# A change to a kernel

A Trainium2 kernel in raw Bass. Each change is traced through the code before it is run; then its result is given, and at the end why.

## The inputs

From the reference program:

~~~python
D_MODEL = 1024
BATCH = 1
SEQ = 512
DEPTH = 2
DEC_BATCH = 8
DEC_SEQ = 4
PAST_LEN = 1024
PAGE_SIZE = 128
N_META = 16
MLA_HEADS = 16
Q_LORA = 256
KV_LORA = 256
QK_NOPE = 64
QK_ROPE = 32
V_HEAD = 64
MLA_SCALE = (QK_NOPE + QK_ROPE) ** -0.5
ROPE_BASE = 10000.0
Q_BLOCK = 128
GLA_HEADS = 4
GLA_DK = D_MODEL // 2 // GLA_HEADS
GLA_DV = D_MODEL // GLA_HEADS
GLA_SCALE = GLA_DK ** -0.5
GATE_RANK = 16
GATE_TAU = 16.0
CHUNK = 64
D_FF = 4 * D_MODEL
EPS = 1e-6
N_MLA_LAYERS = (DEPTH + 1) // 2
N_GLA_LAYERS = DEPTH // 2
kernel_name = 'hybrid_mla_gla_decoder_step'
~~~

The reference program's inputs, by name, type and shape:

~~~text
x_prompt: float32 [1, 512, 1024]
x_sample: float32 [8, 4, 1024]
cache_ckv: float32 [1, 80, 128, 256]
cache_kpe: float32 [1, 80, 128, 32]
state_gla: float32 [1, 8, 4, 128, 256]
page_table: int32 [8, 8]
meta_tokens: float32 [16, 1024]
norm_pre_mix: float32 [2, 1024]
norm_post_mix: float32 [2, 1024]
norm_pre_mlp: float32 [2, 1024]
norm_post_mlp: float32 [2, 1024]
mla_w_in: float32 [1, 1024, 544]
mla_q_norm: float32 [1, 256]
mla_w_uq: float32 [1, 256, 1536]
mla_kv_norm: float32 [1, 256]
mla_w_uk: float32 [1, 256, 16, 64]
mla_w_uv: float32 [1, 256, 16, 64]
mla_w_o: float32 [1, 1024, 1024]
gla_w_in: float32 [1, 1024, 3088]
gla_w_gate: float32 [1, 16, 512]
gla_b_gate: float32 [1, 512]
gla_norm: float32 [1, 256]
gla_w_o: float32 [1, 1024, 1024]
mlp_w_up: float32 [2, 1024, 4096]
mlp_w_down: float32 [2, 4096, 1024]
~~~

## The kernel

This version passes the check below. Parts that the changes do not touch are left out, as marked.

~~~python
from contextlib import ExitStack
import numpy as np
import concourse.bass as bass
from concourse import mybir
F32 = mybir.dt.float32
F32R = mybir.dt.float32r
BF16 = mybir.dt.bfloat16
I32 = mybir.dt.int32
ALU = mybir.AluOpType
ACT = mybir.ActivationFunctionType
AX_X = mybir.AxisListType.X
AX_XY = mybir.AxisListType.XY
P = 128
D = 1024
DC = D // P
META, SEQ, NB, NS = 16, 512, 8, 4
NP = META + SEQ
NSAM = NB * NS
T = NP + NSAM
HALF = T // 2
FF = 4 * D
HEADS, NOPE, ROPE, VH = 16, 64, 32, 64
QH = NOPE + ROPE
LORA = 256
LC = LORA // P
PAGE = 128
PAGES = 8
PAST = PAGE * PAGES
SCALE = QH ** -0.5
GH, GK, GV = 4, 128, 256
# ... lines 31 to 35 left out
PAIRS = HEADS // 2
KEYS = [(P * j, min(P, NP - P * j)) for j in range(5)]
UNITS = 9
OUTS = 5
N_UNIT = PAIRS * UNITS
def pieces(p):
    return ("QR0 QR1 RT0 RT1 " if p % 2 == 0 else "").split() + "QN0 QN1 KN0 KN1".split()
PIECE = {(p, t): sum(len(pieces(k)) for k in range(p)) + i for p in range(PAIRS) for i, t in enumerate(pieces(p))}
ACT_PIECE = {t: i for i, t in enumerate(t for t in PIECE if t[1][:2] in ("QR", "KN"))}
DVE_PIECE = {t: i for i, t in enumerate(t for t in PIECE if t[1][:2] in ("RT", "QN"))}
def unit_banks(n):
    p, k = n // UNITS, n % UNITS
    return [(2 * p + k) % 4] if k < 8 else [2 * p % 4, 2 * p % 4 + 1]
def banks_before(n):
    return max([m for m in range(n) if set(unit_banks(m)) & set(unit_banks(n))], default=None)
def piece_at(n):
    p, k = n // UNITS, n % UNITS
    if p + 1 >= PAIRS or k >= 8:
        return None
    todo = pieces(p + 1)
# ... lines 56 to 61 stand in the diff
    return n // UNITS * OUTS + n % UNITS // 2
NGT = 7
TILES = [(0, META)] + [(META + P * i, P) for i in range(SEQ // P)] + [(NP, NSAM)]
NT = len(TILES) - 1
ARRIVAL = (1, 0, NT, 2, 3, 4)
# ... lines 67 to 69 left out
G_MLA_O = G_MLA_IN + 4
G_MLP = [G_MLA_O + 8, 0]
G_GLA_IN = G_MLP[0] + 64
G_GLA_O = G_GLA_IN + 24
G_MLP[1] = G_GLA_O + 8
G_END = G_MLP[1] + 64
G_LAST = [G_MLA_O, G_MLP[0] + 56, G_GLA_O, G_MLP[1] + 56]
# ... lines 77 to 79 left out
DUOS = NB // 2
QF = (LORA + ROPE) // 32
# ... lines 82 to 87 left out
GLA_COL = {f"{kind}{i}": at + P * i for kind, at, n in (("q", 0, GH), ("k", GH * GK, GH), ("v", 2 * GH * GK, DC),
# ... lines 89 to 94 left out
W_OF = {t: G_GLA_IN + i for i, t in enumerate(GLA_BLOCKS)}
R_OF = {t: G_GLA_IN + i for i, t in enumerate(GLA_READ)}
TURN_OF = {t: i for i, t in enumerate(GLA_TURNS)}
def read_at(g):
    if g < G_GLA_IN:
        return g
    if g < G_GLA_O:
        return R_OF[GLA_BLOCKS[g - G_GLA_IN]]
    return g + N_PSEUDO
def pair_at(g):
    if g < G_GLA_IN:
        return g % 2
    if g < G_GLA_O:
        t = GLA_BLOCKS[g - G_GLA_IN]
        return (G_GLA_IN + GLA_PAIRS.index(t)) % 2 if t in GLA_PAIRS else 2
    return (g - len(GLA_BLOCKS) + len(GLA_PAIRS)) % 2
def tokens(layer):
    return META if layer else 0
# ... lines 113 to 118 stand in the diff
C_GTRI = C_ID + P
C_GSAM = C_GTRI + P
C_SCAN = C_GSAM + P
N_GLA_CONST = C_SCAN + T
C_ROT = 0
# ... lines 124 to 132 left out
def constants():
# ... lines 134 to 136 left out
    h = ROPE // 2
    rot = np.zeros((ROPE, ROPE), np.float32)
    rot[h + np.arange(h), np.arange(h)] = -1.0
    rot[np.arange(h), h + np.arange(h)] = 1.0
    pos = np.concatenate([np.arange(NP), np.tile(PAST + np.arange(NS), NB)]).astype(np.float32)
# ... lines 142 to 161 left out
def trunk(nc, x_prompt, x_sample, cache_ckv, cache_kpe, state_gla, page_table, meta_tokens, norm_pre_mix,
# ... lines 163 to 167 left out
    with ctx:
# ... lines 169 to 175 left out
        gain = sb("gain", [P, N_GAIN])
# ... lines 177 to 181 left out
        with ExitStack() as s:
            act_hi = sb_in(s, "act_hi", [P, DC, T], F32R)
            act_lo = sb_in(s, "act_lo", [P, DC, T], F32R)
# ... lines 185 to 199 left out
        with ExitStack() as s:
            rope_tmp, rope_q = [sb_in(s, f"rope{i}", [P, T]) for i in range(2)]
# ... lines 202 to 207 left out
        rstd_post = sb("rstd_post", [P, T])
# ... lines 209 to 216 left out
        with ExitStack() as s:
# ... lines 218 to 222 left out
            with ExitStack() as s2:
                ukT += [sb_in(s2, "ukT1", [P, PAIRS, P])]
                qs = sb_in(s2, "qs", [P, PAIRS, NSAM])
                qrs = sb_in(s2, "qrs", [P, PAIRS // 2, NSAM])
# ... lines 227 to 230 left out
                qT = [sb_in(s2, f"qT{i}", [QH, T]) for i in range(4)]
# ... lines 232 to 260 left out
        with ExitStack() as s:
# ... lines 262 to 266 left out
            sqy = sb_in(s, "sqy", [P, 3, T])
# ... lines 268 to 304 left out
        ps = ctx.enter_context(nc.psum_tensor("ps", [P, 8, 512], F32))
# ... lines 306 to 309 left out
        def last_bank(u, b):
            return 2 * pair_at(G_LAST[u] + b) if b < 7 else 4
        def next_bank(u, b):
            return 2 * pair_at(G_NEXT[u] + b) if b < 2 else 4
        def part(u, h):
            t0 = first_token(POST[u])
            w = (T - t0) // 2
            return slice(t0 + w * h, t0 + w * h + w)
        def width(u):
            return (T - first_token(POST[u])) // 2
# ... lines 320 to 328 left out
        def slot(g):
            return g % 2 if g < G_MLA_O else (g + 2) % SPLIT
# ... lines 331 to 359 left out
        blk_mm = sem("blk_mm")
        blk_read = sem("blk_read")
        squared = sem("squared")
        sq_added = sem("sq_added")
        act_rounded = sem("act_rounded")
        act_ready = sem("act_ready")
        y_normed = sem("y_normed")
        x_updated = sem("x_updated")
        half_mm = sem("half_mm")
        half_read = sem("half_read")
        half_squared = sem("half_squared")
# ... lines 371 to 399 left out
        dve_piece = sem("dve_piece")
        turned_queries = sem("turned_queries")
        piece_mm = sem("piece_mm")
        q_roped = sem("q_roped")
        q_sampled = sem("q_sampled")
        s_mm = sem("s_mm")
# ... lines 406 to 473 left out
        def cols(w, at):
# ... lines 475 to 562 left out
        def _(pool):
# ... lines 564 to 636 left out
            def load_keys(b):
                at = [pool.value_load(pages[0:1, b * PAGES + g:b * PAGES + g + 1], min_val=0,
                                      max_val=cache_ckv.shape[1] - 1) for g in range(PAGES)]
                if b in (2, 3, 7):
                    pool.wait_ge(piece_mm, len(PIECE))
                    pool.wait_ge(q_roped, HEADS)
                    pool.wait_ge(q_sampled, PAIRS + PAIRS // 2)
                elif b in (4, 5, 6):
                    pool.wait_ge(o_split, PAIRS * OUTS)
# ... lines 646 to 656 left out
            pool.wait_ge(x_updated, 16 * 2)
            pool.wait_ge(half_read, 6 * 1 + 3)
            pool.wait_ge(blk_read, read_at(G_GLA_IN))
# ... lines 660 to 690 left out
        def _(act):
            def round_block(g, it=0):
                act.wait_ge(w_loaded[raw_slot(g)], it * (16 * 4 // RAW) + 16 * (g // RAW + 1))
                if g >= SPLIT:
                    act.wait_ge(blk_mm, it * 4 + read_at(g - SPLIT) + 1)
                elif g >= 2:
                    act.wait_ge(blk_mm, g - 1)
                nc.scalar.copy(w_hi[slot(g)][:], w_raw[raw_slot(g)][:]).then_inc(w_rounded, 1)
            def round_x(c, row, t0=0):
                nc.scalar.activation(act_hi[:, c, t0:T], x[:, c, t0:T], ACT.Identity, scale=gain[:, row + c:row + c + 1])\
                    .then_inc(act_rounded, 1)
            def square_y(u, j):
                k = ADDED * POST[u] + j
                cols = slice(first_token(POST[u]), T)
                act.wait_ge(blk_read, read_at(G_LAST[u]) + j + 1)
                if k >= 2:
# ... lines 707 to 717 stand in the diff
                act.wait_ge(norm_root, k)
                nc.scalar.activation(out[:, part(u, h)], std[:, part(u, h)], ACT.Exp, scale=-0.5).then_inc(norm_inverse, 1)
            def post_inverse(u, h):
                act.wait_ge(post_summed, 2 * u + h + 1)
                inverse(4 * u + h + 1, u, h, rstd_post)
            def pre_move(u, h):
                act.wait_ge(part_mm, 2 * u + h + 1)
                act.wait_ge(norm_inverse, 4 * u + h + 1)
                nc.scalar.copy(std[:, part(u, h)], ps[:, 6 + h, 0:width(u)]).then_inc(part_moved, 1)
# ... lines 727 to 734 stand in the diff
            def boundary(u, row):
                g = G_LAST[u] + 5 + SPLIT
# ... lines 737 to 763 stand in the diff
            nc.scalar.preload_act_table_set("sqrt_and_others")
            act.wait_ge(ones_set, 1)
            for i in ARRIVAL:
                n = TILES[i][1]
                act.wait_ge(x_in[i], 16)
                last = nc.scalar.activation(x_sq[0:n, i, :], x_tok[0:n, i, :], ACT.Square, accum_out=ssq[0:n, i:i + 1])
# ... lines 770 to 776 left out
            def square_lat(g):
                act.wait_ge(blk_read, g + 1)
                if g >= LC:
                    act.wait_ge(lat_summed, 1)
                nc.scalar.activation(sq[g % 2][:], lat[:, g, :], ACT.Square).then_inc(lat_squared, 1)
# ... lines 782 to 813 left out
            def place_c(i):
                n = TILES[i][1]
                act.wait_ge(c_turned, i + 1)
                nc.scalar.copy(ctok[0:n, i, :] if i < NT else ctok_s[:], ps[0:n, 4 + i % 2, 0:LORA + ROPE]).then_inc(c_placed, 1)
            def take_piece(p, t):
                a = int(t[2])
                act.wait_ge(piece_mm, PIECE[p, t] + 1)
                if t[:2] == "QR":
                    if p:
                        act.wait_ge(q_roped, 2 * p)
                    nc.scalar.activation(rope_q[:, HALF * a:HALF * a + HALF], ps[:, 7, 0:HALF], ACT.Copy, scale=SCALE)\
                        .then_inc(act_piece, 1)
                else:
                    if p >= 2:
                        act.wait_ge(s_mm, UNITS * (p - 1))
# ... lines 829 to 832 left out
            def exp_scores(n):
# ... lines 834 to 840 left out
                else:
                    w, rows = NP, 64
                    dst = lprob[:]
                    if n >= UNITS:
                        act.wait_ge(p_turned, n - UNITS + 1)
                at = 512 * unit_banks(n)[0]
                nc.scalar.activation(dst, psf[0:rows, at:at + w], ACT.Exp, bias=stat[0:rows, 0, n % 4:n % 4 + 1],
                                     accum_out=stat[0:rows, 1, n % 4:n % 4 + 1]).then_inc(exp_done, 1)
            def place_probs(n):
# ... lines 850 to 860 left out
                else:
                    if n >= UNITS:
                        act.wait_ge(pv_mm, out_of(n - UNITS) + 1)
                    nc.scalar.copy(lprobT[:], ps[:, 4 + n % 2, 0:64 * len(KEYS)].rearrange("p (k n) -> p k n", n=64))\
                        .then_inc(p_placed, 1)
            def round_out(o):
                p, i = o // OUTS, o % OUTS
                t0, n = KEYS[i]
                act.wait_ge(pv_mm, o + 1)
                nc.scalar.copy(act_hi[:, p, t0:t0 + n], ps[:, 6, 0:n]).then_inc(o_rounded, 1)
# ... lines 871 to 886 left out
            for i, (t0, n) in enumerate(KEYS[0:4]):
                act.wait_ge(v_mm, i + 1)
                nc.scalar.copy(v[0:n, i, :].rearrange("p (a n) -> p a n", a=2),
                               ps[0:n, 2 * (i % 2):2 * (i % 2) + 2, :]).then_inc(v_placed, 1)
            act.wait_ge(v_mm, len(KEYS))
            for a in range(4):
# ... lines 893 to 902 stand in the diff
                    take_piece(*piece_at(n))
            def sample_probs(k):
                act.wait_ge(ss_bias, k + 1)
                act.wait_ge(sp_turned, k)
                nc.scalar.activation(sprob[:].rearrange("p (g q i) -> p q g i", g=PAGES, q=4),
# ... lines 908 to 928 left out
            act.wait_ge(pv_mm, PAIRS * OUTS)
# ... lines 930 to 942 left out
            nc.scalar.copy(act_hi[:, :, NP:T], ps[:, 0, 0:DC * NSAM].rearrange("p (c n) -> p c n", c=DC)).then_inc(o_rounded, 1)
# ... lines 944 to 952 left out
            def hidden_high(layer, g, m, r):
                t0 = tokens(layer)
                act.wait_ge(blk_read, g + 1)
                nc.scalar.activation(h_hi[:, bass.ds(m, 1), t0:T], chunk(r[:, t0:T]), ACT.Square).then_inc(h_rounded, 1)
# ... lines 957 to 988 left out
            def gate_log(h):
                act.wait_ge(blk_mm, R_OF[f"G{h}"] + 1)
# ... lines 991 to 1018 left out
            def norm_out(h):
# ... lines 1020 to 1024 left out
                for i in range(6):
                    src = ps[:, 4 + i // 2, GV * (i % 2):GV * (i % 2) + GV] if i < 4 else ps[:, 7, GV * (i - 4):GV * (i - 4) + GV]
                    last = nc.scalar.activation(og_tok[:, i, :], src, ACT.Identity, scale=orstd[:, i:i + 1])
                last.then_inc(og_tok_ready, 1)
            def out_turned(h):
                at = item_at(f"OS{h}")
                act.wait_ge(turn_mm, TURN_OF[f"OS{h}"] + 1)
                for a in range(2):
                    src = psf[:, at + 512 * a:at + 512 * a + 2 * P].rearrange("p (b s) -> p b s", s=32)[:, :, 0:NS]
# ... lines 1034 to 1036 left out
                at = item_at(f"OT{h}")
# ... lines 1038 to 1073 left out
            def gate_silu(k):
                act.wait_ge(blk_read, R_OF[f"r{k}"] + 1)
# ... lines 1076 to 1116 left out
        def _(dve):
            def split_block(g, it=0):
                dve.wait_ge(w_rounded, it * 4 + g + 1)
                nc.vector.tensor_tensor(w_lo[slot(g)][:], w_raw[raw_slot(g)][:], w_hi[slot(g)][:].bitcast(F32),
                                        ALU.subtract).then_inc(w_split, 1)
            def split_x(f, c, row, t0=0):
                dve.wait_ge(act_rounded, 8 * f + c + 1)
                nc.vector.scalar_tensor_tensor(act_lo[:, c, t0:T], x[:, c, t0:T], gain[:, row + c:row + c + 1],
                                               act_hi[:, c, t0:T].bitcast(F32), ALU.mult, ALU.subtract).then_inc(act_ready, 1)
            def last_half(u, h, i):
                b = 5 + i
                if h == 0:
                    dve.wait_ge(half_mm, 6 * u + i + 1)
                else:
                    dve.wait_ge(blk_mm, read_at(G_LAST[u] + b) + 1)
                src, dst = ps[:, last_bank(u, b) + h, 0:width(u)], y[:, b, part(u, h)]
                done = half_read if h == 0 else blk_read
                if u % 2:
# ... lines 1135 to 1177 stand in the diff
                dve.wait_ge(x_turned, k + 1)
                cs = DC // 2 if k == NT else DC
                nc.vector.tensor_copy(x[:, 0:cs, t0:t0 + n], psf[:, 1024 * (k % 2):1024 * (k % 2) + cs * n]
                                      .rearrange("p (c n) -> p c n", c=cs)).then_inc(x_placed, 1)
                if k == 3:
                    dve.wait_ge(gain_turned, 1)
                    nc.vector.tensor_copy(gain[:], ps[:, 4, 0:N_GAIN]).then_inc(gain_placed, 1)
# ... lines 1185 to 1187 left out
            for i, (t0, n) in enumerate(TILES):
                last = nc.vector.tensor_scalar(sq[0][0:n, t0:t0 + n], ident[0:n, 0:n], rtok[0:n, i:i + 1], None, ALU.mult)
# ... lines 1190 to 1192 left out
            nc.vector.tensor_tensor(tail_w[:], tail_raw[:], gain[:, R_PRE_MIX:R_PRE_MIX + DC].rearrange("p (c o) -> p c o", o=1)
                                    .to_broadcast([P, DC, ROPE]), ALU.mult).then_inc(tail_split, 1)
# ... lines 1195 to 1210 left out
            def place_latent(g):
                dve.wait_ge(blk_mm, g + 1)
                nc.vector.tensor_tensor(halves(lat[:, g, :]), blk_ps(g), halves(rstd_pre[:]), ALU.mult).then_inc(blk_read, 1)
            def invert_lat(k):
                dve.wait_ge(lat_rooted, k + 1)
                dve.wait_ge(lat_rstd, k)
                nc.vector.reciprocal(rstd_post[:, 0:QT], std[:, 0:QT]).then_inc(lat_inverted, 1)
            def norm_lat(k, row):
                dve.wait_ge(lat_rstd, k + 1)
                for c in range(LC):
                    g, b = LC * k + c, (4, 3)[k]
                    nc.vector.scalar_tensor_tensor(quarters(lat[:, g, :]), quarters(lat[:, g, :]), gain[:, row + c:row + c + 1],
                                                   ps[:, b:b + 4, 0:QT], ALU.mult, ALU.mult).then_inc(lat_ready, 1)
# ... lines 1224 to 1237 left out
            for q in range(4):
                nc.vector.tensor_tensor(kT[NOPE:QH, 0, QT * q:QT * q + QT], k4[32 * q:32 * q + 32, :], kpe_tmp[32 * q:32 * q + 32, :],
                                        ALU.add).then_inc(kpe_ready, 1)
            invert_lat(1)
            norm_lat(1, R_KV)
            def take_piece(p, t):
                a = int(t[2])
                at = slice(HALF * a, HALF * a + HALF)
                dve.wait_ge(piece_mm, PIECE[p, t] + 1)
                if t[:2] == "RT":
                    nc.vector.tensor_tensor(rope_tmp[:, at], ps[:, 7, 0:HALF], mcst[:, C_COS + T + HALF * a:C_COS + T + HALF * (a + 1)],
                                            ALU.mult).then_inc(dve_piece, 1)
                    if a:
                        nc.vector.tensor_tensor(rope_q[:], rope_q[:], mcst[:, C_COS:C_COS + T], ALU.mult).then_inc(turned_queries, 1)
                    return
                if p >= 2:
                    dve.wait_ge(s_mm, UNITS * (p - 1))
                if a:
                    nc.vector.tensor_scalar(qs[:, p, :].rearrange("p (s b) -> p b s", b=NB),
                                            ps[:, 7, NP - HALF:HALF].rearrange("p (b s) -> p b s", b=NB), SCALE, None, ALU.mult)\
                        .then_inc(q_sampled, 1)
                for hh in range(2):
# ... lines 1260 to 1276 stand in the diff
                at = 512 * unit_banks(n)[0]
                dve.wait_ge(s_mm, n + 1)
                nc.vector.tensor_reduce(stat[0:rows, 0, n % 4:n % 4 + 1], psf[0:rows, at:at + w], AX_X, ALU.max, negate=True)\
                    .then_inc(bias_ready, 1)
            def norm_probs(n):
                k = n % UNITS
# ... lines 1283 to 1287 left out
                nc.vector.tensor_scalar(pr, pr, stat[0:rows, 2, n % 4:n % 4 + 1], None, ALU.mult).then_inc(p_normed, 1)
            def split_out(o):
                p, i = o // OUTS, o % OUTS
                t0, n = KEYS[i]
                dve.wait_ge(o_rounded, o + 1)
                nc.vector.tensor_tensor(act_lo[:, p, t0:t0 + n], ps[:, 6, 0:n], act_hi[:, p, t0:t0 + n].bitcast(F32), ALU.subtract)\
                    .then_inc(o_split, 1)
            def turn_pages(b, part=None):
                cut = slice(0, PAGES) if part is None else slice(2 * part, 2 * part + 2)
                w = 32 * (cut.stop - cut.start)
                if not part:
# ... lines 1299 to 1302 left out
                last = nc.vector.transpose(pgT[b % 3][:, 0:LORA // 32, 32 * cut.start:32 * cut.start + w].rearrange("p f (g i) -> p g f i", i=32),
                                           pg_ckv[b % PG_S][:, cut, :].rearrange("p g (f i) -> p g f i", i=32))
                if cut.stop == PAGES:
                    last = nc.vector.transpose(pgT[b % 3][:, QF - 1, 0:PAST // 4], pg_kpe[b][:].rearrange("p g i -> p (g i)"))
                    last.then_inc(pg_turned, 1)
# ... lines 1308 to 1322 stand in the diff
                    turn_pages((n - (N_UNIT - 8)) // 4, n % 4)
            def turn_queries(g):
                dve.wait_ge(qlat_mm, g + 1)
                for hh in range(2):
                    last = nc.vector.transpose(qrep[:, 0:QF - 1, 4 * g:4 * g + 4, :].rearrange("p f (a h) n -> p h a f n", h=2)[:, hh],
                                               ps[:, query_bank(g) + hh, :].rearrange("p (a f n) -> p a f n", a=2, n=32))
                last.then_inc(qlat_turned, 1)
            def sample_stats(k):
                dve.wait_ge(ss_mm, k + 1)
                new = ps[:, 0:4, PAST // 4:KW]
                nc.vector.tensor_tensor(new, new, mcst[:, C_SMASK + NSAM * k:C_SMASK + NSAM * (k + 1)].rearrange("p (q i) -> p q i", q=4),
                                        ALU.add).then_inc(ss_step, 1)
                dve.wait_ge(ss_step, k + 1)
                nc.vector.tensor_reduce(sstat[:, 0:1], ps[:, 0:4, 0:KW], AX_XY, ALU.max, negate=True).then_inc(ss_bias, 1)
            def invert_sums(k):
                dve.wait_ge(ss_exp, k + 1)
                dve.wait_ge(so_scaled, k)
                nc.vector.tensor_tensor(sstat[:, 3:4], sstat[:, 1:2], sstat[:, 2:3], ALU.add).then_inc(sum_added, 1)
# ... lines 1341 to 1358 left out
            dve.wait_ge(o_rounded, PAIRS * OUTS + 1)
            nc.vector.tensor_tensor(act_lo[:, :, NP:T], ps[:, 0, 0:DC * NSAM].rearrange("p (c n) -> p c n", c=DC),
                                    act_hi[:, :, NP:T].bitcast(F32), ALU.subtract).then_inc(o_split, 1)
            def last_product(u):
                cols = slice(first_token(POST[u]), T)
                for j in range(5):
                    g = G_LAST[u] + j
                    dve.wait_ge(blk_mm, read_at(g) + 1)
                    if u % 2:
                        nc.vector.tensor_tensor(halves(y[:, j, cols]), blk_ps(g), halves(y[:, j, cols]), ALU.add).then_inc(blk_read, 1)
                    else:
                        nc.vector.tensor_copy(halves(y[:, j, cols]), blk_ps(g)).then_inc(blk_read, 1)
                    if g + SPLIT < G_END:
                        split_block(g + SPLIT)
            def mlp_up(layer, q):
                g0 = G_MLP[layer]
                t0 = tokens(layer)
                with dve.Fori(0, 2) as it:
                    for j in range(4):
                        dve.wait_ge(blk_mm, it * 4 + q * 16 + (read_at(g0) + j + 1))
                        dve.wait_ge(h_ready, it * 4 + q * 8 + (layer * 32 + j + 1))
                        nc.vector.scalar_tensor_tensor(halves(relu[j % 2][:, t0:T]), blk_ps(g0 + j), 0.0,
                                                       halves(rstd_pre[:, t0:T]), ALU.max, ALU.mult).then_inc(blk_read, 1)
                        split_block(g0 + j + SPLIT, q * 4 + it)
            def mlp_down(layer, q):
                g0 = G_MLP[layer] + 8
                t0 = tokens(layer)
                with dve.Fori(0, 2) as it:
                    for j in range(4):
                        dve.wait_ge(blk_mm, it * 4 + q * 16 + (read_at(g0) + j + 1))
                        yc = y[:, bass.ds(it * 4 + j, 1), t0:T].rearrange("p o (h n) -> p (o h) n", h=2)
                        if isinstance(q, int):
                            nc.vector.tensor_copy(yc, blk_ps(g0 + j)).then_inc(blk_read, 1)
                        else:
                            nc.vector.tensor_tensor(yc, blk_ps(g0 + j), yc, ALU.add).then_inc(blk_read, 1)
                        split_block(g0 + j + SPLIT, q * 4 + it)
            def mlp(layer, u):
                g0, t0 = G_MLP[layer], tokens(layer)
                for h in range(2):
                    dve.wait_ge(norm_inverse, 4 * u + h + 3)
                    for i in range(3):
                        if h == 0:
                            dve.wait_ge(half_mm, 6 * u + 3 + i + 1)
                        else:
                            dve.wait_ge(blk_mm, read_at(g0 + i) + 1)
                        nc.vector.scalar_tensor_tensor(relu[i][:, part(u, h)], ps[:, next_bank(u, i) + h, 0:width(u)], 0.0,
                                                       rstd_pre[:, part(u, h)], ALU.max, ALU.mult)\
                            .then_inc(half_read if h == 0 else blk_read, 1)
# ... lines 1407 to 1446 left out
            def first_items():
                for h in range(2):
                    dve.wait_ge(norm_inverse, 4 * 1 + h + 3)
                    for i, dst in enumerate((gq[0], gk, vT[0])):
# ... lines 1451 to 1454 left out
                        src = ps[:, next_bank(1, i) + h, 0:HALF]
# ... lines 1456 to 1597 left out
            row = R_POST_MLP + 8
# ... lines 1599 to 1620 left out
        def _(pe):
# ... lines 1622 to 1630 left out
            def block_product(g, it, ins_hi, ins_lo, ready=None):
                t0 = tokens(g >= G_GLA_O)
                pe.wait_ge(w_split, it * 4 + g + 1)
                if g >= 2:
                    pe.wait_ge(blk_read, it * 4 + read_at(g) - 1)
                product(blk_ps(g), (w_hi[slot(g)], w_lo[slot(g)]), (ins_hi, ins_lo), t0, (T - t0) // 2, ready).then_inc(blk_mm, 1)
            def first_blocks(g, ins_hi, ins_lo, ready):
                t0 = tokens(g >= G_GLA_O)
                n = (T - t0) // 2
                for b in range(2):
                    pe.wait_ge(w_split, g + b + 1)
                    pe.wait_ge(blk_read, read_at(g) + b - 1)
                for c in range(DC):
                    ready(c)
                    for b in range(2):
# ... lines 1646 to 1650 left out
                        if c == DC - 1:
                            last.then_inc(blk_mm, 1)
            def post_total(u, h):
                w = width(u)
                pe.wait_ge(sq_added, ADDED * (POST[u] + 1))
                pe.wait_ge(half_added, 4 * u + 2 * h + 2)
                pe.wait_ge(half_squared, 6 * u + 3 * h + 3)
# ... lines 1658 to 1661 left out
                nc.tensor.matmul(ps[:, 6 + h, 0:w], ones[:], ssum[:, part(u, h)], start=True, stop=False)
                nc.tensor.matmul(ps[:, 6 + h, 0:w], ones[:], sqy[:, 2, part(u, h)], start=False, stop=True).then_inc(post_summed, 1)
            def pre_parts(u, h):
                pe.wait_ge(x_squared, 16 * u + 8 * h + 8)
                pe.wait_ge(norm_root, 4 * u + h + 1)
                for r in range(2):
                    for j in range(4):
                        last = nc.tensor.matmul(ps[32 * j:32 * j + 32, 6 + h, 0:width(u)], ones[:, 0:32],
                                                sqx[u][h][:, 4 * r + j, 0:width(u)], start=(r == 0), stop=(r == 1),
                                                tile_position=(0, 32 * j))
                last.then_inc(part_mm, 1)
# ... lines 1673 to 1682 stand in the diff
                for i in range(3):
                    pe.wait_ge(w_split, g + 5 + i + 1)
                    if i < 2:
                        pe.wait_ge(blk_read, read_at(g + 5 + i) - 1)
                    elif u == 2:
                        pe.wait_ge(st_ready, GH)
                    for c in range(DC):
                        last = half_chunk(ps[:, last_bank(u, 5 + i), 0:width(u)], g + 5 + i, c, ins, part(u, 0))
# ... lines 1691 to 1727 stand in the diff
                n = TILES[i][1]
                pe.wait_ge(x_in[i], 16)
                if k >= 2:
                    pe.wait_ge(x_placed, k - 1)
                for c in range(DC):
                    at = 1024 * (k % 2) + n * c
                    last = nc.tensor.transpose(psf[:, at:at + n], x_tok[0:n, i, P * c:P * c + P], ident[0:n, 0:n])
# ... lines 1735 to 1740 left out
            for i, (t0, n) in enumerate(TILES):
                b, at = (6, t0) if i < 4 else (7, t0 - (META + 3 * P))
                last = nc.tensor.matmul(ps[:, b, at:at + n], ones[0:n, :], sq[0][0:n, t0:t0 + n], start=True, stop=True)
# ... lines 1744 to 1752 left out
            def total_lat(k):
# ... lines 1754 to 1756 left out
                else:
                    pe.wait_ge(blk_read, 4)
# ... lines 1759 to 1785 left out
            block_product(0, 0, act_hi, act_lo, ready=lambda c: pe.wait_ge(act_ready, c + 1))
# ... lines 1787 to 1789 left out
            def piece(p, t):
                a = int(t[2])
                i = PIECE[p, t]
                if i:
# ... lines 1794 to 1796 left out
                    else:
                        pe.wait_ge(dve_piece, DVE_PIECE[before] + 1)
# ... lines 1799 to 1935 left out
            def latent_queries(g):
                if g == 3:
                    pe.wait_ge(qlat_turned, 1)
                for p in (2 * g, 2 * g + 1):
                    for c in range(LC):
                        for q in range(4):
                            for hh in range(2):
                                at = LORA * (p % 2) + P * c
# ... lines 1944 to 2063 left out
            def turn(t, src, pad):
                at = item_at(t)
# ... lines 2066 to 2136 left out
            def turn_outs(h):
                pair_free(f"OS{h}")
                for a in range(2):
                    for r in range(2):
                        at = item_at(f"OS{h}") + 512 * a + P * r
# ... lines 2142 to 2144 left out
                for a in range(2):
                    for i in range(4):
                        at = item_at(f"OT{h}") + 512 * a + P * i
# ... lines 2148 to 2238 left out
~~~

## The check

Each version is built for the chip and then run in the instruction-level simulator with its race detector on. The run must end, and the outputs must be finite and agree with the reference within bounds. A version can fail by a data race, a semaphore race, a deadlock, NaN or inf, wrong values, a read of memory that it has not written, or a refusal by the build. The simulator fills memory that was never written with NaN and refuses most reads of bytes that still belong to an earlier tile.

## Change 1, to the kernel above

~~~diff
--- before.py
+++ after.py
@@ -56,6 +56,10 @@
     if len(todo) == 8:
         return p + 1, todo[k]
     return (p + 1, todo[k // 2]) if k % 2 == 0 else None
+def rotary_at(n):
+    p, k = n // UNITS, n % UNITS
+    at = (6, 7) if p % 2 else (4, 6)
+    return (p + 1, at.index(k)) if p + 1 < PAIRS and k in at else None
 def out_at(n):
     return out_of(n) if n % UNITS in (1, 3, 5, 7, 8) else None
 def out_of(n):
@@ -113,6 +117,15 @@
 R_PRE_MIX, R_POST_MIX, R_PRE_MLP, R_POST_MLP = 0, 16, 32, 48
 R_Q, R_KV, R_GLA, R_BG = 64, 66, 68, 70
 N_GAIN = 74
+LATE_FIRST = (5, 6, 7, 0, 1, 2, 3, 4)
+LATE_AT = (1, 3, 5)
+def half_order(u, h):
+    return LATE_FIRST if h and u < 3 else range(DC)
+def from_psum(u, h, k):
+    return h == 1 and u % 2 == 0 and k < 3
+def normed_at(u, h, k):
+    at = [(v, g, j) for v in range(4) for g in range(2) for j in range(DC)]
+    return sum(not from_psum(*t) for t in at if t <= (u, h, k))
 POST = N_POST_MIX0, N_POST_MLP0, N_POST_MIX1, N_POST_MLP1 = range(4)
 ADDED = 5
 C_ID = 0
@@ -707,11 +720,19 @@
                     act.wait_ge(sq_added, k - 1)
                 nc.scalar.activation(sq[k % 2][:, cols], y[:, j, cols], ACT.Square).then_inc(squared, 1)
             def square_last(u, h, i):
-                if h == 0:
-                    act.wait_ge(half_read, 6 * u + i + 1)
+                if u % 2:
+                    if h == 0:
+                        act.wait_ge(half_read, 6 * u + i + 1)
+                    else:
+                        act.wait_ge(blk_read, read_at(G_LAST[u] + 5 + i) + 1)
+                    src = y[:, 5 + i, part(u, h)]
                 else:
-                    act.wait_ge(blk_read, read_at(G_LAST[u] + 5 + i) + 1)
-                nc.scalar.activation(sqy[:, i, part(u, h)], y[:, 5 + i, part(u, h)], ACT.Square).then_inc(half_squared, 1)
+                    if h == 0:
+                        act.wait_ge(half_mm, 6 * u + i + 1)
+                    else:
+                        act.wait_ge(blk_mm, read_at(G_LAST[u] + 5 + i) + 1)
+                    src = ps[:, last_bank(u, 5 + i) + h, 0:width(u)]
+                nc.scalar.activation(sqy[:, i, part(u, h)], src, ACT.Square).then_inc(half_squared, 1)
             def inverse(k, u, h, out):
                 nc.scalar.activation(std[:, part(u, h)], ps[:, 6 + h, 0:width(u)], ACT.Ln, bias=eps[:, 0:1], scale=1.0 / D)\
                     .then_inc(norm_root, 1)
@@ -727,8 +748,9 @@
             def pre_inverse(u, h):
                 act.wait_ge(pre_summed, 2 * u + h + 1)
                 inverse(4 * u + h + 3, u, h, rstd_pre)
-            def round_half(u, h, c, row):
-                act.wait_ge(x_updated, 16 * u + 8 * h + c + 1)
+            def round_half(u, h, k, row):
+                c = half_order(u, h)[k]
+                act.wait_ge(x_updated, 16 * u + 8 * h + k + 1)
                 nc.scalar.activation(act_hi[:, c, part(u, h)], x[:, c, part(u, h)], ACT.Identity, scale=gain[:, row + c:row + c + 1])\
                     .then_inc(act_rounded, 1)
                 nc.scalar.activation(sqx[u][h][:, c, 0:width(u)], x[:, c, part(u, h)], ACT.Square).then_inc(x_squared, 1)
@@ -737,27 +759,31 @@
                 for i in range(3):
                     square_last(u, 0, i)
                 post_inverse(u, 0)
-                for c in range(2):
-                    round_half(u, 0, c, row)
+                for k in range(2):
+                    round_half(u, 0, k, row)
                 square_last(u, 1, 0)
+                for k in range(2, 4):
+                    round_half(u, 0, k, row)
+                square_last(u, 1, 1)
                 round_block(g)
-                for c in range(2, 4):
-                    round_half(u, 0, c, row)
-                square_last(u, 1, 1)
+                for k in range(4, 6):
+                    round_half(u, 0, k, row)
+                if u % 2 == 0:
+                    square_last(u, 1, 2)
+                round_half(u, 0, 6, row)
+                if u % 2:
+                    square_last(u, 1, 2)
+                round_half(u, 0, 7, row)
+                post_inverse(u, 1)
                 round_block(g + 1)
-                round_half(u, 0, 4, row)
-                square_last(u, 1, 2)
-                for c in range(5, 8):
-                    round_half(u, 0, c, row)
-                post_inverse(u, 1)
-                for c in range(2):
-                    round_half(u, 1, c, row)
+                for k in range(2):
+                    round_half(u, 1, k, row)
                 round_block(g + 2)
-                for c in range(2, 6):
-                    round_half(u, 1, c, row)
+                for k in range(2, 5):
+                    round_half(u, 1, k, row)
                 pre_move(u, 0)
-                for c in range(6, 8):
-                    round_half(u, 1, c, row)
+                for k in range(5, 8):
+                    round_half(u, 1, k, row)
                 pre_inverse(u, 0)
                 pre_move(u, 1)
                 pre_inverse(u, 1)
@@ -893,10 +919,10 @@
                 last = nc.scalar.copy(v[0:META, 4, 256 * a:256 * a + 256], ps[32 * a:32 * a + META, 0, 0:256])
             last.then_inc(v_placed, 1)
             for n in range(N_UNIT + 4):
+                if n >= 4 and out_at(n - 4) is not None:
+                    round_out(out_at(n - 4))
                 if n < N_UNIT:
                     exp_scores(n)
-                if n >= 4 and out_at(n - 4) is not None:
-                    round_out(out_at(n - 4))
                 if 2 <= n < N_UNIT + 2:
                     place_probs(n - 2)
                 if n < N_UNIT and piece_at(n) in ACT_PIECE:
@@ -1135,43 +1161,48 @@
                     nc.vector.tensor_tensor(dst, src, dst, ALU.add).then_inc(done, 1)
                 else:
                     nc.vector.tensor_copy(dst, src).then_inc(done, 1)
-            def update(u, h, c, row):
-                cols = part(u, h)
-                if c == 0:
+            def update(u, h, k, row):
+                c, cols = half_order(u, h)[k], part(u, h)
+                if k == 0:
                     dve.wait_ge(norm_inverse, 4 * u + h + 1)
-                nc.vector.scalar_tensor_tensor(y[:, c, cols], y[:, c, cols], gain[:, row + c:row + c + 1], rstd_post[:, cols],
-                                               ALU.mult, ALU.mult).then_inc(y_normed, 1)
-            def add_update(u, h, c):
-                cols = part(u, h)
-                dve.wait_ge(y_normed, 16 * u + 8 * h + c + 1)
+                if from_psum(u, h, k):
+                    dve.wait_ge(blk_mm, read_at(G_LAST[u] + c) + 1)
+                    nc.vector.scalar_tensor_tensor(y[:, c, cols], ps[:, last_bank(u, c) + 1, 0:width(u)], gain[:, row + c:row + c + 1],
+                                                   rstd_post[:, cols], ALU.mult, ALU.mult).then_inc(blk_read, 1)
+                else:
+                    nc.vector.scalar_tensor_tensor(y[:, c, cols], y[:, c, cols], gain[:, row + c:row + c + 1], rstd_post[:, cols],
+                                                   ALU.mult, ALU.mult).then_inc(y_normed, 1)
+            def add_update(u, h, k):
+                c, cols = half_order(u, h)[k], part(u, h)
+                if from_psum(u, h, k):
+                    dve.wait_ge(blk_read, read_at(G_LAST[u] + c) + 1)
+                else:
+                    dve.wait_ge(y_normed, normed_at(u, h, k))
                 nc.vector.tensor_tensor(x[:, c, cols], x[:, c, cols], y[:, c, cols], ALU.add).then_inc(x_updated, 1)
-            def split_half(u, h, c, row):
-                cols = part(u, h)
-                dve.wait_ge(act_rounded, DC + 16 * u + 8 * h + c + 1)
+            def split_half(u, h, k, row):
+                c, cols = half_order(u, h)[k], part(u, h)
+                dve.wait_ge(act_rounded, DC + 16 * u + 8 * h + k + 1)
                 nc.vector.scalar_tensor_tensor(act_lo[:, c, cols], x[:, c, cols], gain[:, row + c:row + c + 1],
                                                act_hi[:, c, cols].bitcast(F32), ALU.mult, ALU.subtract).then_inc(act_ready, 1)
-            def next_inputs(u, h, cs, row_out, row_in):
-                for c in cs:
-                    update(u, h, c, row_out)
-                    add_update(u, h, c)
-                    if c:
-                        split_half(u, h, c - 1, row_in)
-                    if c == DC - 1:
-                        split_half(u, h, c, row_in)
+            def next_inputs(u, h, row_out, row_in):
+                update(u, h, 0, row_out)
+                for k in range(DC):
+                    if k < DC - 1:
+                        update(u, h, k + 1, row_out)
+                    add_update(u, h, k)
+                    if k:
+                        split_half(u, h, k - 1, row_in)
+                    if u % 2 and h == 0 and k in LATE_AT:
+                        last_half(u, 1, LATE_AT.index(k))
+                split_half(u, h, DC - 1, row_in)
             def boundary(u, row_out, row_in):
                 g = G_LAST[u] + 5 + SPLIT
                 for i in range(3):
                     last_half(u, 0, i)
-                next_inputs(u, 0, range(0, 2), row_out, row_in)
-                last_half(u, 1, 0)
-                next_inputs(u, 0, range(2, 4), row_out, row_in)
-                last_half(u, 1, 1)
+                next_inputs(u, 0, row_out, row_in)
                 split_block(g)
-                next_inputs(u, 0, range(4, 5), row_out, row_in)
-                last_half(u, 1, 2)
-                next_inputs(u, 0, range(5, 8), row_out, row_in)
                 split_block(g + 1)
-                next_inputs(u, 1, range(8), row_out, row_in)
+                next_inputs(u, 1, row_out, row_in)
                 split_block(g + 2)
             for k, i in enumerate(ARRIVAL):
                 t0, n = TILES[i]
@@ -1260,17 +1291,18 @@
                     last = nc.vector.tensor_scalar(qT[2 * (p % 2) + hh][0:NOPE, at], ps[NOPE * hh:NOPE * hh + NOPE, 7, 0:HALF],
                                                    SCALE, None, ALU.mult)
                 last.then_inc(dve_piece, 1)
-                if a:
-                    dve.wait_ge(turned_queries, p // 2 + 1)
-                    dve.wait_ge(dve_piece, DVE_PIECE[p - p % 2, "RT1"] + 1)
-                    if p % 2 == 0:
-                        nc.vector.tensor_tensor(qrs[:, p // 2, :].rearrange("p (s b) -> p b s", b=NB),
-                                                rope_q[:, NP:T].rearrange("p (b s) -> p b s", b=NB),
-                                                rope_tmp[:, NP:T].rearrange("p (b s) -> p b s", b=NB), ALU.add).then_inc(q_sampled, 1)
-                    for hh in range(2):
-                        k = ROPE * (2 * (p % 2) + hh)
-                        nc.vector.tensor_tensor(qT[2 * (p % 2) + hh][NOPE:QH, :], rope_q[k:k + ROPE, :], rope_tmp[k:k + ROPE, :],
-                                                ALU.add).then_inc(q_roped, 1)
+            def add_rotary(p, hh):
+                dve.wait_ge(turned_queries, p // 2 + 1)
+                dve.wait_ge(dve_piece, DVE_PIECE[p - p % 2, "RT1"] + 1)
+                if p >= 2:
+                    dve.wait_ge(s_mm, UNITS * (p - 1))
+                if p % 2 == 0 and hh == 0:
+                    nc.vector.tensor_tensor(qrs[:, p // 2, :].rearrange("p (s b) -> p b s", b=NB),
+                                            rope_q[:, NP:T].rearrange("p (b s) -> p b s", b=NB),
+                                            rope_tmp[:, NP:T].rearrange("p (b s) -> p b s", b=NB), ALU.add).then_inc(q_sampled, 1)
+                k = ROPE * (2 * (p % 2) + hh)
+                nc.vector.tensor_tensor(qT[2 * (p % 2) + hh][NOPE:QH, :], rope_q[k:k + ROPE, :], rope_tmp[k:k + ROPE, :],
+                                        ALU.add).then_inc(q_roped, 1)
             def max_scores(n):
                 k = n % UNITS
                 w, rows = (P * (k // 2 + 1), P) if k < 8 else (NP, 64)
@@ -1308,15 +1340,19 @@
             for t in pieces(0):
                 if (0, t) in DVE_PIECE:
                     take_piece(0, t)
+            for hh in range(2):
+                add_rotary(0, hh)
             for n in range(N_UNIT + 4):
+                if n >= 4 and out_at(n - 4) is not None:
+                    split_out(out_at(n - 4))
                 if n < N_UNIT:
                     max_scores(n)
                 if 1 <= n < N_UNIT + 1:
                     norm_probs(n - 1)
-                if n >= 4 and out_at(n - 4) is not None:
-                    split_out(out_at(n - 4))
                 if n < N_UNIT and piece_at(n) in DVE_PIECE:
                     take_piece(*piece_at(n))
+                if n < N_UNIT and rotary_at(n) is not None:
+                    add_rotary(*rotary_at(n))
                 if N_UNIT - 8 <= n < N_UNIT:
                     if n == N_UNIT - 8:
                         dve.wait_ge(s_mm, N_UNIT - UNITS)
@@ -1673,10 +1709,10 @@
             def pre_total(u, h):
                 pe.wait_ge(part_moved, 2 * u + h + 1)
                 nc.tensor.matmul(ps[:, 6 + h, 0:width(u)], mean32[:], std[:, part(u, h)], start=True, stop=True).then_inc(pre_summed, 1)
-            def half_chunk(out, g, c, ins, cols):
+            def half_chunk(out, g, c, ins, cols, order=range(DC)):
                 for k, (w, a) in enumerate(((w_hi, ins[0]), (w_hi, ins[1]), (w_lo, ins[0]))):
-                    last = nc.tensor.matmul(out, w[slot(g)][:, c, :], a[:, c, cols], start=(c == 0 and k == 0),
-                                            stop=(c == DC - 1 and k == 2))
+                    last = nc.tensor.matmul(out, w[slot(g)][:, c, :], a[:, c, cols], start=(c == order[0] and k == 0),
+                                            stop=(c == order[-1] and k == 2))
                 return last
             def last_blocks(u, ins):
                 g = G_LAST[u]
@@ -1691,37 +1727,37 @@
                     last.then_inc(half_mm, 1)
                 for i in range(3):
                     for c in range(DC):
-                        if i == 0 and c == 3:
+                        if i == 0 and c == 2 + u % 2:
                             post_total(u, 0)
                         last = half_chunk(ps[:, last_bank(u, 5 + i) + 1, 0:width(u)], g + 5 + i, c, ins, part(u, 1))
                     last.then_inc(blk_mm, 1)
             def next_blocks(u):
                 g = G_NEXT[u]
                 def chunk_product(h, i, c):
-                    return half_chunk(ps[:, next_bank(u, i) + h, 0:width(u)], g + i, c, (act_hi, act_lo), part(u, h))
+                    return half_chunk(ps[:, next_bank(u, i) + h, 0:width(u)], g + i, c, (act_hi, act_lo), part(u, h), half_order(u, h))
                 pe.wait_ge(half_read, 6 * u + 3)
                 for i in range(3):
                     pe.wait_ge(w_split, g + i + 1)
                     for c in range(DC):
                         if i == 0:
-                            if c == DC - 1:
+                            if c == DC - 2 + u % 2:
                                 post_total(u, 1)
                             pe.wait_ge(act_ready, DC + 16 * u + c + 1)
                         last = chunk_product(0, i, c)
                     last.then_inc(half_mm, 1)
                 pe.wait_ge(blk_read, read_at(G_LAST[u] + 7) + 1)
                 pre_parts(u, 0)
-                for c in range(DC):
-                    if c == 3:
+                for k, c in enumerate(half_order(u, 1)):
+                    if k == 3:
                         pre_total(u, 0)
-                    if c == 5:
+                    if k == 5:
                         pre_parts(u, 1)
-                    if c == 6:
+                    if k == 6:
                         pre_total(u, 1)
-                    pe.wait_ge(act_ready, DC + 16 * u + 8 + c + 1)
+                    pe.wait_ge(act_ready, DC + 16 * u + 8 + k + 1)
                     for i in range(3):
                         last = chunk_product(1, i, c)
-                        if c == DC - 1:
+                        if k == DC - 1:
                             last.then_inc(blk_mm, 1)
             pe.wait_ge(ident_in, 16)
             for k, i in enumerate(ARRIVAL):
~~~

### Trace

1. The hunks, in order.
 - `rotary_at`: a schedule for the rotary adds.
 - `LATE_FIRST`, `half_order`, `from_psum`, `normed_at`: chunk order and `y_normed` counts.
 - `square_last`: for even u it reads `ps` instead of `y`, after `half_mm` or `blk_mm`.
 - `round_half` and the Activation `boundary`: order by k, moved squares.
 - Activation attention loop: `round_out` goes before `exp_scores`.
 - `update`, `add_update`, `split_half`, `next_inputs` and the Vector `boundary`: for even u, second half, chunks 5, 6, 7 come straight from PSUM and count on `blk_read`.
 - `add_rotary` leaves `take_piece`; `split_out` goes before `max_scores`.
 - PE: `half_chunk` gains an order; `post_total` is issued one chunk earlier for even u; `next_blocks` follows `half_order`.

2. Does `rotary_at` keep `qT`, `rope_q` and `rope_tmp` ordered? For odd p, the next pair has eight pieces: RT1 at k=3, QN1 at k=5, and the adds at k=6 and 7. For even p, the four pieces sit at k=0, 2, 4, 6, QN1 at k=2, and the adds at 4 and 6. Pair 0 is done before the loop, and pair 7 at p=6. Each add waits for `turned_queries` p//2+1 and for RT1. For p>=2 it also waits for `s_mm` at UNITS*(p-1), so `qT[2*(p%2)+hh]` has lost its reader p-2. The next QR piece waits for `q_roped` 2*p, which the earlier pairs' adds reach. `q_sampled` keeps its order qs0, qrs0, qs1. These accesses are ordered.

3. Can the swapped `round_out` and `split_out` block? At iteration n they need `pv_mm` of unit n-4. Its probabilities are normalised at iteration n-3 and placed at n-2, both earlier in these queues. PE's own order around `pv_mm` is left out, so nothing printed shows a cycle.

4. Counts of `y_normed`. For u=0 h=0, eight increments. For h=1, k=0..2 increment `blk_read` instead; k=3 gives `normed_at(0,1,3)` = 9, and `update(0,1,3)` makes the ninth. For u=1, h=0, k=0 the total is 13+1 = 14. For u=3 the deficit is 6. `add_update` takes the same function, so the count closes. The lines that finish u=3 are left out.

5. Who frees the second-half banks for even u? `last_half(u,1,...)` is now called only under `u % 2`. `update(u,1,0..2)` increments `blk_read` for 5, 6, 7 in that order, so `read_at(G_LAST[u]+7)+1` is still reached. `next_blocks` waits for it before it writes those banks. Is this a cycle? `update(u,1,0)` waits for `norm_inverse` 4u+2, which needs `post_total(u,1)`; PE issues that at i=0, c=6, before the `blk_read` wait. It needs `half_squared` 6u+6; `square_last(u,1,2)` follows rounds 0..5, which depend on Vector updates. `split_block(g+1)` needs `round_block(g+1)`, after `post_inverse(u,1)`; PE has served that at i=0. No cycle.

6. Odd u: `last_half(1,1,0..2)` runs after k=1, 3, 5. Activation needs them after rounds 1, 3 and 6. Round 2 follows the square of block 5, whose `blk_read` came at k=1; `split_half` of chunk 2 comes later, at k=3. `post_total(1,1)` at c=7 needs round 6 only. This order runs through.

7. Second-half order on PE, Activation and Vector. For u<3, k=0 is chunk 5 and k=7 is chunk 4. `x_updated`, `act_rounded` and `act_ready` all count k, and the three engines index c through `half_order`. The accumulation starts at `order[0]`=5 and stops at `order[-1]`=4. At k=3 PE waits in `pre_total(u,0)` for `pre_move`, which follows round k=4; that needs only Vector work. At k=5, `pre_parts(u,1)` needs all eight rounds, which again do not need PE. It closes.

8. PSUM reads for h=1, even u. Activation squares `ps[:, last_bank(u, 5 + i) + 1, ...]` after `blk_mm`. Vector reads the same bank in `update(u,1,k)`, after `norm_inverse` 4u+2, thus after `post_summed` and `half_squared` 6u+6. The two readers are apart.

9. PSUM reads for h=0, even u. Vector, in `last_half(u,0,i)`: `dve.wait_ge(half_mm, 6 * u + i + 1)`, then `tensor_copy(dst, src)` from `ps[:, last_bank(u, b) + h, 0:width(u)]`. Activation, new: `act.wait_ge(half_mm, 6 * u + i + 1)`, then a Square of `ps[:, last_bank(u, 5 + i) + h, 0:width(u)]`. For u=0, i=0 both wait for `half_mm` 1 and both read bank `last_bank(0,5)`, all 128 partitions, 280 columns. Does anything order them? Previously Activation waited for `half_read`, which Vector's copy increments; that wait is gone on this branch. `half_squared` is not waited on by the copy. `half_mm` releases both at once, so they overlap unless one engine happens to be late. The same holds for i=1, 2 and for u=2.

10. Is an overlap of two reads a fault? The Trainium skill's page "PSUM — Partial Sum Buffer" says any two different engines on one bank and quadrant collide, a ScalarE read with a VectorE read included, with wrong data for the readers. The printed attention code separates such readers: `split_out` waits for `o_rounded`, and the scores pass through `bias_ready`. Whether the simulator's detector counts read against read is not printed.

11. Does PE overwrite the h=0 banks under Activation's read? `next_blocks` waits for `half_read` 6u+3, which no longer covers Activation. PE has already passed `post_total(u,0)`, which waits for `half_squared` 6u+3, so the squares are finished. That write is safe.

12. Weighing: chunk order, counts and waits close where printed. The one unordered pair is step 9, at the first boundary, u=0: Vector's copy and Activation's square on one PSUM bank after the same `half_mm` value. By the bank rule it is a conflict; if the detector tolerates two reads, the version would likely pass. The forecast is a PSUM bank conflict, with considerable doubt about the detector.

Verdict before the run: it fails with a data race (chance of passing: 46 in 100).

### Result

The version failed with a data race.

~~~text
PsumBankConflict: PSUM bank conflict (core 0): Activation READ(ps) and the earlier DVE READ(ps) both use PSUM bank 2, partitions 0-31, and nothing orders them: the earlier instruction is DVE instruction #446 and engine Activation is only synchronized with DVE instructions through #444.
Prior Instruction I-5689 : DVE TensorCopy wait:S[half_mm]>=1 out=[dt.float32@y_set+2800:[[4480, 128], [1, 280]]] in=[dt.float32@ps_set+1024:[[4096, 128], [1, 280]]]  update:S[half_read]++1
Current Instruction I-3516 : ACT Activation wait:S[half_mm]>=1 out=[dt.float32@sqy_set:[[1680, 128], [1, 280]]] in=[dt.float32@ps_set+1024:[[4096, 128], [1, 280]], 0, 1, 0] func=ActivationFunctionType.Square  update:S[half_squared]++1
~~~

## Trying a fix

Step 9 found it: DVE's copy #446 and Activation's Square both wait only for `half_mm` 1 and read PSUM bank 2. A repair must order the readers; restoring `half_read` on the even branch does, for u=0 and u=2, while the Square still reads `ps`.

~~~diff
--- before.py
+++ after.py
@@ -729,5 +729,5 @@
                 else:
                     if h == 0:
-                        act.wait_ge(half_mm, 6 * u + i + 1)
+                        act.wait_ge(half_read, 6 * u + i + 1)
                     else:
                         act.wait_ge(blk_mm, read_at(G_LAST[u] + 5 + i) + 1)
~~~

`half_read` 6u+i+1 is raised by that very copy, so its read ends before the Square starts. The copies open Vector's `boundary` and need no square, so no cycle forms; PE waits for `half_squared` before reusing the bank. Second-half readers stay apart through `norm_inverse`. No count moves. What remains is a later fault hidden by this one, perhaps in the left-out lines that finish u=3. Chance of passing: 86 in 100.

The patched version passed the check.

The run confirms that the restored wait orders the pair; it ran in the simulator and not on a chip. The patch cures the fault and keeps the Square's source in `ps`. It gives up the Square's release straight from `half_mm` in the first half of even `u`: the Square again follows the copy. That the copies of u=2 raise `half_read` to 13, 14 and 15 leans on the increments in `first_items`, which are left out. Another place to mend was `last_half`, where the copy of even `u` could also wait on `half_squared` 6u+i+1.

## Why change 1 failed

The rule is in the checker's message and in the Trainium skill's PSUM page: two different engines on one bank and quadrant need an order, two reads included. Before the change, Activation waited on `half_read`, which the copy increments, and then read `y`.

By that page, overlapping reads on a chip raise `PSUM_COLLISION` and the readers mostly get wrong data (not run).

The trace in hindsight. The forecast was right, and by the right cause: step 9 found the exact pair, half and semaphore value. The result settles step 10's doubt: the checker counts read against read.

False words in step 7: rounds that "again do not need PE". `update` for k=0..2 with even u waits on `blk_mm`, and k=0 waits on `norm_inverse`, which follows PE's `post_summed`; rounds k=5..7 also stand behind `pre_move(u, 0)`, which waits on PE's `part_mm`. That PE work is issued earlier, so the conclusion holds, as the patched version's run bears out. "needs only Vector work" also omits `round_block(g+2)`, with its `w_loaded` and `blk_mm` waits.

False in step 6: `post_total(1,1)` "needs round 6 only"; it also waits on `sq_added` and `half_added`.

Steps 3, 4 and 10 lean partly on left-out lines: PE's `pv_mm` order, the end of u=3 and the wait on `bias_ready`.

To carry over. When a change moves one engine's source from an SBUF copy to the PSUM bank itself, check that a wait still separates it from the engine making the copy: accesses to one bank and quadrant by different engines, two reads included, conflict when nothing orders them.
